# Rework of the seven-product GEMM evacuation and of the column-split ending of the feed-forward's last block

A Trainium2 kernel in Tile, reviewed for correctness before it was run.

## The reference

~~~python
import jax, jax.numpy as jnp
from jax import lax
import numpy as np
D_MODEL = 2048
BATCH = 1
SEQ = 256
DEPTH = 2
GRID_W = 64
HEAD_DIM = 128
NA_HEADS = D_MODEL // HEAD_DIM
NA_WIN_ROWS = 8
NA_WIN_COLS = 16
DIL_GROUPS = ((128, 1), (512, 4), (2048, 16))
DIL_HEADS = 8
ROPE_THETA = 500000.0
ROPE_DIM = HEAD_DIM // 4
D_FF = 4 * D_MODEL
N_MIXERS = 2
BLOCK_Q = 128
EPS = 1e-6
NEG = -1e30
kernel_name = "hybrid_natten_dilated_encoder"
def rms_norm(x, g):
    xf = x.astype(jnp.float32)
    y = xf * lax.rsqrt(jnp.mean(xf * xf, axis=-1, keepdims=True) + EPS)
    return (y * g.astype(jnp.float32)).astype(x.dtype)
def sq_relu_mlp(h, w1, w2):
    return jnp.square(jax.nn.relu(h @ w1)) @ w2
def neighbourhood_attention(h, w_qkv, rpb, w_o):
    B, T, _ = h.shape
    rows = T // GRID_W
    kh = min(NA_WIN_ROWS, rows)
    kw = NA_WIN_COLS
    qkv = (h @ w_qkv).reshape(B, rows, GRID_W, 3, NA_HEADS, HEAD_DIM)
    q = qkv[:, :, :, 0] * (HEAD_DIM ** -0.5)
    k = qkv[:, :, :, 1]
    v = qkv[:, :, :, 2]
    cols = np.arange(GRID_W)
    col_start = np.clip(cols - kw // 2, 0, GRID_W - kw)
    col_mask = (cols[None, :] >= col_start[:, None]) & (cols[None, :] < col_start[:, None] + kw)
    col_idx = np.clip(cols[None, :] - cols[:, None] + NA_WIN_COLS - 1, 0, 2 * NA_WIN_COLS - 2)
    rpb_cols = rpb[:, :, col_idx].transpose(0, 2, 1, 3)
    mask = jnp.asarray(col_mask)[:, None, :]
    def one_row(r):
        rs = jnp.clip(r - kh // 2, 0, rows - kh)
        q_r = lax.dynamic_index_in_dim(q, r, axis=1, keepdims=False)
        k_r = lax.dynamic_slice_in_dim(k, rs, kh, axis=1)
        v_r = lax.dynamic_slice_in_dim(v, rs, kh, axis=1)
        row_off = rs + jnp.arange(kh) - r
        bias = jnp.take(rpb_cols, row_off + NA_WIN_ROWS - 1, axis=2)
        s = jnp.einsum('bqhd,brwhd->bhqrw', q_r, k_r).astype(jnp.float32)
        s = s + bias.astype(jnp.float32)[None]
        s = jnp.where(mask, s, NEG)
        p = jax.nn.softmax(s, axis=(-2, -1))
        return jnp.einsum('bhqrw,brwhd->bqhd', p.astype(v.dtype), v_r)
    out = lax.map(one_row, jnp.arange(rows))
    out = out.transpose(1, 0, 2, 3, 4).reshape(B, T, NA_HEADS * HEAD_DIM)
    return out @ w_o
def apply_partial_rotary(x, cos, sin):
    half = ROPE_DIM // 2
    x1 = x[..., :half]
    x2 = x[..., half:ROPE_DIM]
    return jnp.concatenate([x1 * cos - x2 * sin, x2 * cos + x1 * sin, x[..., ROPE_DIM:]], axis=-1)
def banded_attention(q, k, v, half):
    L, hd = q.shape[-2], q.shape[-1]
    lead = q.shape[:-2]
    nl = len(lead)
    qb = min(BLOCK_Q, L)
    nb = -(-L // qb)
    pad = nb * qb - L
    qp = jnp.pad(q, [(0, 0)] * nl + [(0, pad), (0, 0)]).reshape(*lead, nb, qb, hd)
    kp = jnp.pad(k, [(0, 0)] * nl + [(half, half + pad), (0, 0)])
    vp = jnp.pad(v, [(0, 0)] * nl + [(half, half + pad), (0, 0)])
    idx = np.arange(nb)[:, None] * qb + np.arange(qb + 2 * half)[None, :]
    kb = jnp.take(kp, idx, axis=-2)
    vb = jnp.take(vp, idx, axis=-2)
    qpos = np.arange(nb)[:, None] * qb + np.arange(qb)[None, :]
    kpos = idx - half
    valid = ((np.abs(kpos[:, None, :] - qpos[:, :, None]) <= half)
             & (kpos[:, None, :] >= 0) & (kpos[:, None, :] < L))
    s = jnp.einsum('...nqd,...nkd->...nqk', qp, kb).astype(jnp.float32)
    s = jnp.where(jnp.asarray(valid), s, NEG)
    lse = jax.nn.logsumexp(s, axis=-1)
    p = jnp.exp(s - lse[..., None])
    o = jnp.einsum('...nqk,...nkd->...nqd', p.astype(v.dtype), vb)
    o = o.reshape(*lead, nb * qb, hd)[..., :L, :]
    lse = lse.reshape(*lead, nb * qb)[..., :L]
    return o, lse
def dilated_attention(h, w_qkv, w_o):
    B, T, _ = h.shape
    G = len(DIL_GROUPS)
    qkv = (h @ w_qkv).reshape(B, T, G, 3, DIL_HEADS, HEAD_DIM)
    pos = jnp.arange(T, dtype=jnp.float32)
    inv_freq = ROPE_THETA ** (-jnp.arange(0, ROPE_DIM, 2, dtype=jnp.float32) / ROPE_DIM)
    ang = pos[:, None] * inv_freq[None, :]
    cos = jnp.cos(ang)[:, None, :].astype(h.dtype)
    sin = jnp.sin(ang)[:, None, :].astype(h.dtype)
    outs, lses = [], []
    for g, (window, dil) in enumerate(DIL_GROUPS):
        L = T // dil
        n_side = (window // 2) // dil
        def split(t):
            return t.reshape(B, L, dil, DIL_HEADS, HEAD_DIM).transpose(0, 3, 2, 1, 4)
        q = apply_partial_rotary(qkv[:, :, g, 0], cos, sin) * (HEAD_DIM ** -0.5)
        k = apply_partial_rotary(qkv[:, :, g, 1], cos, sin)
        v = qkv[:, :, g, 2]
        o, lse = banded_attention(split(q), split(k), split(v), n_side)
        outs.append(o.transpose(0, 3, 2, 1, 4).reshape(B, T, DIL_HEADS, HEAD_DIM))
        lses.append(lse.transpose(0, 3, 2, 1).reshape(B, T, DIL_HEADS))
    wts = jax.nn.softmax(jnp.stack(lses, axis=0), axis=0)
    o = jnp.einsum('gbth,gbthd->bthd', wts.astype(h.dtype), jnp.stack(outs, axis=0))
    return o.reshape(B, T, DIL_HEADS * HEAD_DIM) @ w_o
def setup_inputs(seed: int = 0) -> dict:
    key = jax.random.key(seed)
    ks = jax.random.split(key, 16)
    f32 = jnp.float32
    G = len(DIL_GROUPS)
    def w(k, shape, fan_in):
        return jax.random.normal(k, shape, f32) * (fan_in ** -0.5)
    def gain(k):
        return 1.0 + 0.02 * jax.random.normal(k, (D_MODEL,), f32)
    return {
        "x": jax.random.normal(ks[0], (BATCH, SEQ, D_MODEL), f32),
        "na_norm": gain(ks[1]),
        "na_wqkv": w(ks[2], (D_MODEL, 3 * NA_HEADS * HEAD_DIM), D_MODEL),
        "na_rpb": 0.1 * jax.random.normal(ks[3], (NA_HEADS, 2 * NA_WIN_ROWS - 1, 2 * NA_WIN_COLS - 1), f32),
        "na_wo": w(ks[4], (NA_HEADS * HEAD_DIM, D_MODEL), NA_HEADS * HEAD_DIM),
        "ffn0_norm": gain(ks[5]),
        "ffn0_w1": w(ks[6], (D_MODEL, D_FF), D_MODEL),
        "ffn0_w2": w(ks[7], (D_FF, D_MODEL), D_FF),
        "dil_norm": gain(ks[8]),
        "dil_wqkv": w(ks[9], (D_MODEL, G * 3 * DIL_HEADS * HEAD_DIM), D_MODEL),
        "dil_wo": w(ks[10], (DIL_HEADS * HEAD_DIM, D_MODEL), DIL_HEADS * HEAD_DIM),
        "ffn1_norm": gain(ks[11]),
        "ffn1_w1": w(ks[12], (D_MODEL, D_FF), D_MODEL),
        "ffn1_w2": w(ks[13], (D_FF, D_MODEL), D_FF),
        "final_norm": gain(ks[14]),
    }
def reference(x, na_norm, na_wqkv, na_rpb, na_wo, ffn0_norm, ffn0_w1, ffn0_w2,
              dil_norm, dil_wqkv, dil_wo, ffn1_norm, ffn1_w1, ffn1_w2, final_norm):
    mixer_norms = (na_norm, dil_norm)
    ffns = ((ffn0_norm, ffn0_w1, ffn0_w2), (ffn1_norm, ffn1_w1, ffn1_w2))
    for i in range(DEPTH):
        m = i % N_MIXERS
        hn = rms_norm(x, mixer_norms[m])
        if m == 0:
            x = x + neighbourhood_attention(hn, na_wqkv, na_rpb, na_wo)
        else:
            x = x + dilated_attention(hn, dil_wqkv, dil_wo)
        g, w1, w2 = ffns[i]
        x = x + sq_relu_mlp(rms_norm(x, g), w1, w2)
    return rms_norm(x, final_norm)
_drawn_inputs = setup_inputs
def setup_inputs(seed=0):
    import zlib
    import numpy as np
    out = dict(_drawn_inputs(seed))
    spreads = {}
    factors = {'na_norm': 7.214,
     'na_rpb': 2.717,
     'ffn0_norm': 2.935,
     'dil_norm': 8.0,
     'ffn1_norm': 12.824,
     'final_norm': 7.816}
    for name, (base, spread) in spreads.items():
        noise = np.random.default_rng([zlib.crc32(name.encode()), seed]).standard_normal(out[name].shape)
        drawn = base * np.exp(spread * noise) if base else spread * noise
        out[name] = __import__('jax').numpy.asarray(drawn.astype(out[name].dtype))
    for name, factor in factors.items():
        out[name] = (out[name] * factor).astype(out[name].dtype)
    return out
~~~

## The kernel before

This version passed the check below.

Parts that the change does not touch are left out, as marked.

~~~python
from contextlib import ExitStack
import concourse.bass as bass
import concourse.tile as tile
from concourse import mybir
from concourse.masks import make_identity
from concourse._compat import with_exitstack
F32 = mybir.dt.float32
F32R = mybir.dt.float32r
AF = mybir.ActivationFunctionType
ALU = mybir.AluOpType
AX = mybir.AxisListType
P = 128
T = 256
D = 2048
KT = D // P
NB = D // 512
HD = 128
DFF = 8192
EPS = 1e-6
SCALE = HD ** -0.5
GRID_W = 64
ROWS = T // GRID_W
RPB = 15 * 31
# ... lines 24 to 34 left out
def tile_encoder(ctx: ExitStack, tc: tile.TileContext, ins, out):
    nc = tc.nc
    const = ctx.enter_context(tc.tile_pool(name="const", bufs=1))
    xpool = ctx.enter_context(tc.tile_pool(name="xpool", bufs=4))
    opool = ctx.enter_context(tc.tile_pool(name="opool", bufs=4))
    wpool = ctx.enter_context(tc.tile_pool(name="wpool", bufs=3))
    hlpool = ctx.enter_context(tc.tile_pool(name="hlpool", bufs=4))
    small = ctx.enter_context(tc.tile_pool(name="small", bufs=4))
    psum = ctx.enter_context(tc.tile_pool(name="psum", bufs=1, space=bass.MemoryType.PSUM))
    ctx.enter_context(tc.manual_schedule())
    x = const.tile([P, 2, D], F32, name="x")
    ident = const.tile([P, P], F32, name="ident")
    make_identity(nc, ident)
    warm = const.tile([P, 1], F32, name="warm")
    nc.vector.memset(warm, 1.0)
    nc.scalar.sqrt(warm, warm)
    gT = const.tile([P, 4, KT], F32, name="gT")
    namask = const.tile([P, GRID_W], F32, name="namask")
    banks = psum.tile([P, 8, 512], F32, name="banks")
    class Part:
        pool = guard = None
        def begin(self, name):
            self.end()
            self.name = name
            self.guard = tc.tile_pool(name=name, bufs=1, reuse_waits="tile")
            self.pool = self.guard.__enter__()
        def end(self):
            if self.guard is not None:
                self.guard.__exit__(None, None, None)
# ... lines 64 to 66 left out
    def scratch(shape, name):
        if part.name[0] == "f":
            return part.pool.tile(shape, F32, name=name, tag="t", bufs=2)
        return part.pool.tile(shape, F32, name=name, tag="p", bufs=5)
    class Banks:
        pair, single = 2, 1
        spare, order = [], None
        def acc(self):
            self.pair, self.order = (self.pair + 1) % 3, None
            return banks[:, 2 * self.pair:2 * self.pair + 2, :]
# ... lines 77 to 87 left out
    def load(i):
# ... lines 89 to 91 left out
        s.w = wpool.tile([P, 4, 512], F32, name="w", tag="w")
# ... lines 93 to 95 left out
    def load_half(i, u):
        nc.sync.dma_start(steps[i].w[:, 2 * u:2 * u + 2, :], steps[i].loads[0][0][:, 2 * u:2 * u + 2, :])
    def subtract(engine, out, a, b):
        engine.tensor_tensor(out=out, in0=a, in1=b, op=ALU.subtract)
    def add(engine, out, a, b):
        engine.tensor_tensor(out=out, in0=a, in1=b, op=ALU.add)
    def two_parts(s, u):
        hi = hlpool.tile([P, 2, 512], F32R, name="wh", tag="wh")
        lo = hlpool.tile([P, 2, 512], F32R, name="wl", tag="wl")
# ... lines 105 to 124 left out
    def prep_x(s, n):
        w = s.w
        if n == 0:
            t = s.sums = part.pool.tile([P, 4, 512], F32, name="sums", tag="sums", bufs=1)
# ... lines 129 to 131 left out
        elif n == 1:
            hi, lo = two_parts(s, 1)
            split(hi, lo, w[:, 2:4, :])
            s.hs = part.pool.tile([P, 4, 512], F32R, name="hs", tag="hs", bufs=2)
            nc.scalar.copy(s.hs, s.sums)
        elif n == 2:
            ls = part.pool.tile([P, 4, 512], F32R, name="ls", tag="ls", bufs=2)
# ... lines 139 to 153 left out
    def gemm_cols(w, col, xT, nk, done):
        acc = {}
        made = []
        for k in range(nk):
            def quarter(s, n, k=k):
                if k == 0:
                    if s is steps[0]:
                        n = (0, 2, 1, 3)[n]
                    if n % 2 == 0:
                        acc[n // 2] = ps.acc()
                    js, parts = range(n // 2 * 2, n // 2 * 2 + 2), range(n % 2 * 2, n % 2 * 2 + 2)
                else:
                    js, parts = range(4), (n,)
                for j in js:
                    o = acc[j // 2][:, j % 2, :]
                    cs = slice(j * P, (j + 1) * P)
                    for a in parts:
                        xt = xT[k][:, a]
                        first = k == 0 and a == 0
                        last = k == nk - 1 and a == 3
                        nc.tensor.matmul(o, s.hi[a][:, cs], xt.rearrange("p h t -> p (h t)"),
                                         start=first, stop=False)
                        nc.tensor.matmul(o[:, :T], s.lo[a][:, cs], xt[:, 0, :],
                                         start=False, stop=last)
            s = Step("a", [(block(w, k, col), 0, 4)], quarter)
            steps.append(s)
            made.append(s)
        for j in range(2):
            def ev(j=j):
                b = part.pool.tile([P, 2, T], F32, name="b", tag="b", bufs=2)
                nc.scalar.copy(b, acc[j][:, :, T:])
                z = part.pool.tile([P, 2, T], F32, name="z", tag="z", bufs=2)
                nc.vector.tensor_tensor(out=z, in0=acc[j][:, :, :T], in1=b, op=ALU.add)
                acc[("z", j)] = z
            made[-1].evac.append(ev)
        made[-1].post.append(lambda: done([acc[("z", j)] for j in range(2)]))
        return made
    def products(o, s, xt, a, ts_, start, stop):
        xh, xl = xt[:, a, 0, ts_], xt[:, a, 1, ts_]
        three(o, (xh, xl), (s.hi[a], s.lo[a]), start, stop)
    def gemm_rows(w, col, xT, ks, acc, first_k, last_k):
        made = []
        for k in ks:
            def quarter(s, a, k=k):
                if k == first_k and a == 0:
                    pair = ps.acc()
                    for tb in range(2):
                        acc[tb] = pair[:, tb, :]
                for tb in range(2):
                    products(acc[tb], s, xT[k], a, slice(tb * P, (tb + 1) * P),
                             k == first_k and a == 0, k == last_k and a == 3)
            s = Step("a", [(block(w, k, col), 0, 4)], quarter)
            steps.append(s)
            made.append(s)
        return made
    def sum_banks():
        if ps.order is None:
            l = ps.pair
            a, b = (l + 1) % 3, (l + 2) % 3
            ps.order = [2 * a, 2 * a + 1, 2 * b, 2 * b + 1, 6, 7, 2 * l, 2 * l + 1]
        order, ps.order = ps.order, ps.order[4:] + ps.order[:4]
        ps.spare = order[4:]
        return {q: order[n] for n, q in enumerate(("2", "4", "S", "3", "1", "6", "7", "5"))}
    STD = {(0, 0): "2", (0, 1): "3", (1, 0): "4", (1, 1): "S"}
    def gemm_pair(w, cp, A, sums_of, order, finish, split_end=False):
        made, q = [], {}
        first_x = [n for n, o in enumerate(order) if o[0] == "x"]
        touched = set()
        def left(pair, which):
            t, u = A[pair // 2], 2 * (pair % 2)
            if which in ("S2", "S3", "S4"):
                c = sums_of[pair]
                return [c[:, h, ("S3", "S2", "S4").index(which), :] for h in range(2)]
            a, ts_ = {"A11": (0, 0), "A12": (1, 0), "S1": (0, 1), "A21": (0, 1), "A22": (1, 1)}[which]
            return [t[:, u + a, h, ts_ * P:(ts_ + 1) * P] for h in range(2)]
        def product(bank, a, b, last):
            if not q:
                q.update({k: banks[:, n, :] for k, n in sum_banks().items()})
            three(q[bank], a, b, bank not in touched, last)
            touched.add(bank)
        X = (("1", "A11", 2), ("2", "A12", 3), ("6", "S2", 6), ("7", "S3", 4), ("5", "S1", 5), ("4", "A22", 7),
             ("3", "S4", 1))
        for n, (kind, pair) in enumerate(order):
            k, u = pair // 2, pair % 2
            loads = [(w[k, 2 * cp + c].rearrange("p (a n) -> p a n", n=512)[:, 2 * u:2 * u + 2, :],
                      2 - 2 * c, 4 - 2 * c) for c in (1, 0)]
            if kind == "x":
                def quarter(s, m, pair=pair, n=n):
                    for bank, a, b in X[2 * m:2 * m + 2]:
                        product(bank, left(pair, a), (s.hi[b], s.lo[b]), n == first_x[-1] and bank in "1567")
            else:
                def quarter(s, m, pair=pair, n=n):
                    tb, c = ((0, 0), (1, 0), (1, 1), (0, 1))[m]
                    for kk in range(2):
                        b = 2 * (1 - c) + kk
                        a = (("A11", "A12"), ("A21", "A22"))[tb][kk]
                        product(STD[tb, c], left(pair, a), (s.hi[b], s.lo[b]), n == len(order) - 1 and kk == 1)
            s = Step(kind, loads, quarter)
            s.even = pair % 2 == 0
            steps.append(s)
            made.append(s)
        if split_end:
            ends = made[-2:]
            for e, s in enumerate(ends):
                def quarter(s, m, e=e):
                    tb, m = m // 2, m % 2
                    pair = order[len(order) - 2 + m][1]
                    for kk in range(2):
                        b = 2 * (1 - e) + kk
                        a = (("A11", "A12"), ("A21", "A22"))[tb][kk]
                        product(STD[tb, e], left(pair, a), (ends[m].hi[b], ends[m].lo[b]), m == 1 and kk == 1)
                s.quarters = quarter
        def begin(m):
            if m == 0:
                C = q["C"] = part.pool.tile([P, 4, 512], F32, name="C", tag="C")
                nc.scalar.copy(C[:, 0, :], q["1"])
                q["U"] = scratch([P, 512], "U")
                subtract(nc.vector, q["U"], q["6"], C[:, 0, :])
            elif m == 1:
                subtract(nc.vector, q["C"][:, 2, :], q["U"], q["7"])
            elif m == 2:
                add(nc.vector, q["C"][:, 1, :], q["U"], q["5"])
            else:
                add(nc.vector, q["C"][:, 3, :], q["C"][:, 2, :], q["5"])
        def end(m):
            C = q["C"]
            if m == 0:
                add(nc.vector, C[:, 0, :], C[:, 0, :], q["2"])
            elif m == 1:
                subtract(nc.vector, C[:, 2, :], q["4"], C[:, 2, :])
            elif m == 2:
                add(nc.vector, C[:, 3, :], C[:, 3, :], q["S"])
            else:
                add(nc.vector, C[:, 1, :], C[:, 1, :], q["3"])
        s = made[first_x[-1] + 1]
        for m in range(4):
            s.after[m].append(lambda m=m: begin(m))
            if not split_end:
                made[-1].after[m].append(lambda m=m: end(m))
        finish(made, q)
        return made
    class Norm:
        def __init__(self, n, perm, pairs=()):
            self.n, self.perm = n, perm
            self.pairs, self.sums = pairs, {}
            self.xT = [None] * NB
            self.ss = small.tile([P, 2, NB], F32, name="ss", tag="ss", bufs=2)
        def squares(self, c):
            for tb in range(2):
                junk = scratch([P, 512], "junk")
                nc.scalar.activation(junk, x[:, tb, c * 512:(c + 1) * 512], AF.Square,
                                     accum_out=self.ss[:, tb, c:c + 1])
        def transposes(self, c, half):
            self.tp = ps.misc()
            for a in range(2):
                kt = 4 * c + 2 * half + a
                for tb in range(2):
                    nc.tensor.transpose(self.tp[:, a, tb * P:(tb + 1) * P], x[:, tb, kt * P:(kt + 1) * P], ident)
        def parts(self, c, half):
            if half == 0:
                self.xT[c] = xpool.tile([P, 4, 2, T], F32R, name="xT", tag="xT")
            xT = self.xT[c]
            if 2 * c + half in self.pairs:
                raw = scratch([P, 2, T], "gx")
                for a in range(2):
                    k = 4 * c + 2 * half + a
                    nc.scalar.activation(raw[:, a, :], self.tp[:, a, :], AF.Copy, scale=gT[:, self.n, k:k + 1])
                self.sums[2 * c + half] = part.pool.tile([P, 2, 3, P], F32R, name="xs", tag="xs", bufs=len(self.pairs))
                sums_and_parts(raw, xT, half, self.sums[2 * c + half])
                return
            for which, a in [(which, 2 * half + a) for which in ("hi", "lo") for a in range(2)]:
                src = self.tp[:, a % 2, :]
# ... lines 326 to 331 left out
                if which == "hi":
                    nc.scalar.activation(hi, src, AF.Copy, scale=g)
                elif self.perm:
                    gx = scratch([P, T], "gx")
                    nc.vector.tensor_scalar(out=gx.rearrange("p (r s j) -> p r s j", s=4, r=4), in0=src,
                                            scalar1=g, scalar2=None, op0=ALU.mult)
                    nc.vector.tensor_tensor(out=xT[:, a, 1, :], in0=gx, in1=xT[:, a, 0, :].bitcast(F32),
                                            op=ALU.subtract)
                else:
                    nc.vector.scalar_tensor_tensor(out=lo, in0=src, scalar=g, in1=hi.bitcast(F32),
                                                   op0=ALU.mult, op1=ALU.subtract)
        def rstd(self):
            r = rsqrt_mean(self.ss)
            self.r = r
            self.rw = small.tile([P, 2, P], F32, name="rw", tag="rw", bufs=1)
            nc.vector.tensor_copy(self.rw, r.unsqueeze(2).to_broadcast([P, 2, P]))
        def rows(self):
            self.bc_ps = ps.misc()
            for tb in range(2):
                nc.tensor.matmul(self.bc_ps[:, 0, tb * P:(tb + 1) * P], self.rw[:, tb, :], ident,
                                 start=True, stop=True)
        def rows_out(self):
            self.bc = small.tile([P, T], F32, name="rbc", tag="rbc", bufs=1)
# ... lines 355 to 364 left out
        def cols_out(self):
            self.r = small.tile([P, 2], F32, name="rstd", tag="rstd", bufs=2)
            nc.vector.tensor_copy(self.r, self.r_ps[:, 0, 0:4].rearrange("p (t u) -> p t u", u=2)[:, :, 0])
    def sums_and_parts(raw, t, half, sums):
        c = scratch([P, 3, P], "c")
        a11, a21, a12, a22 = raw[:, 0, :P], raw[:, 0, P:], raw[:, 1, :P], raw[:, 1, P:]
# ... lines 371 to 379 left out
    def rsqrt_mean(ss):
        a = small.tile([P, 2], F32, name="ms", tag="ms", bufs=2)
        nc.vector.tensor_reduce(out=a, in_=ss, op=ALU.add, axis=AX.X)
        nc.vector.tensor_scalar(out=a, in0=a, scalar1=1.0 / D, scalar2=EPS, op0=ALU.mult, op1=ALU.add)
        r = small.tile([P, 2], F32, name="rstd", tag="rstd", bufs=2)
        nc.scalar.sqrt(r, a)
        nc.vector.reciprocal(r, r)
        u = small.tile([P, 2], F32, name="ru", tag="ru", bufs=2)
# ... lines 388 to 391 left out
        return r
    def add_rows(made, col_block, acc, norm, chunk_done):
        cs = slice(col_block * 512, (col_block + 1) * 512)
        for tb in range(2):
# ... lines 396 to 406 left out
    fin = []
    def at(i, pe=None, post=None, quarter=1):
        later.append((i, pe, post, quarter))
    later_after = []
# ... lines 411 to 429 left out
    def split_v(acc, r):
        hi = part.pool.tile([P, 2, 512], F32R, name="v", tag="mid", bufs=9)
        lo = part.pool.tile([P, 2, 512], F32R, name="v", tag="mid", bufs=9)
# ... lines 433 to 438 left out
    class NaHeads:
        def __init__(self, c):
            self.c = c
        def load_bias(self, h):
            if h == 0:
                pool, tag = ((opool, "o"), (part.pool, "bias"))[self.c % 2]
                self.bias = pool.tile([P, 4, 6, GRID_W], F32, name="bias", tag=tag)
# ... lines 446 to 453 left out
        def qk(self, which):
            t = [part.pool.tile([P, 4, T], F32R, name="qk", tag="mid", bufs=9) for _ in range(2)]
# ... lines 456 to 464 left out
            return done
        def v_out(self, acc):
            self.v = split_v(acc, n0.r)
        def s1_pe(self, h):
# ... lines 469 to 473 left out
        def s1_post(self, h):
            p = part.pool.tile([P, 2, T], F32, name="p", tag="p", bufs=5)
# ... lines 476 to 488 left out
        def s2_post(self, h):
            t = [part.pool.tile([P, 2, T], F32R, name="pT", tag="p", bufs=5) for _ in range(2)]
            split(t[0], t[1], self.pt)
            setattr(self, f"pT{h}", t)
        def s3_pe(self, h):
            o = ps.misc()
            self.o = o
            pT = getattr(self, f"pT{h}")
# ... lines 497 to 499 left out
        def s3_post(self, h):
            if na_oT[self.c] is None:
                na_oT[self.c] = opool.tile([P, 4, 2, T], F32R, name="oT", tag="o")
            t = na_oT[self.c]
            split(t[:, h, 0, :], t[:, h, 1, :], self.o[:, 0, :])
    def softmax(p):
        m = small.tile([P, 2], F32, name="m", tag="m")
        nc.vector.tensor_reduce(out=m, in_=p, op=ALU.max, axis=AX.X, negate=True)
        z = small.tile([P, 2], F32, name="sum", tag="sum")
# ... lines 509 to 516 left out
    NA_TASKS = ("s1", 0), ("s1", 1), ("s2", 0), ("s1", 2), ("s3", 0), ("s2", 1), ("s1", 3), ("s3", 1), \
        ("s2", 2), ("s3", 2), ("s2", 3), ("s3", 3)
    for c in range(4):
        H = NaHeads(c)
        H.done = {}
        for n, which in enumerate("qk"):
            made = gemm_cols(wqkv, n * D + c * 512, n0.xT, 4, lambda zs, H=H, which=which: H.done[which](zs))
            made[-1].evac.insert(0, lambda H=H, which=which: H.done.__setitem__(which, H.qk(which)))
        i = steps.index(made[0])
        for h in range(4):
            at(i + h, None, lambda H=H, h=h: H.load_bias(h))
        acc = {}
        made = gemm_rows(wqkv, 2 * D + c * 512, n0.xT, range(4), acc, 0, 3)
        made[-1].evac.append(lambda H=H, acc=acc: H.v_out(acc))
        i = steps.index(made[0])
        at(i, None, H.mask_bias)
        for n, (task, h) in enumerate(NA_TASKS):
            at(i + 1 + n, lambda H=H, h=h, task=task: getattr(H, task + "_pe")(h),
               lambda H=H, h=h, task=task: getattr(H, task + "_post")(h))
    def out_rows(w, xT, nk, norm, chunk_done, order):
        accs = [{} for _ in range(NB)]
        for c, k in order:
            made = gemm_rows(w, c * 512, xT, [k], accs[c], 0, nk - 1)
            if k == nk - 1:
                add_rows(made, c, accs[c], norm, chunk_done)
    def begin_norm(n, perm, pairs=()):
        norms[n] = Norm(n, perm, pairs)
        return pending_norm(lambda: norms[n], n == 2)
    FF_PAIRS = (3, 5)
    FF_ORDER = [("x" if k in FF_PAIRS else "s", k) for k in range(8)]
    FF_LAST = [FF_ORDER[k] for k in (0, 1, 3, 2, 5, 4, 6, 7)]
    parts = {len(steps) + 9: "feed-forward"}
    out_rows(ins["na_wo"], na_oT, 4, lambda: norms[1], begin_norm(1, False, FF_PAIRS),
             [(c, k) for c in range(3) for k in range(3)] + [(c, 3) for c in range(3)] + [(3, k) for k in range(4)])
    def ffn(norm, w1, w2, next_norm, next_done):
        for g in range(4):
            hT, sums = [None] * 4, {}
            def hidden(made, q, cp, hT=hT, sums=sums):
                i = steps.index(made[-1]) + 1
                def squared_relu(tb, n):
                    c = q["C"][:, 2 * tb + n, :]
                    nc.scalar.activation(c, c, AF.Relu, scale=norm.r[:, tb:tb + 1])
                    nc.scalar.activation(c, c, AF.Square)
                for m, (tb, n) in enumerate(((0, 0), (1, 0), (1, 1), (0, 1))):
                    at_after(i, m, lambda tb=tb, n=n: squared_relu(tb, n))
                for r in range(4):
                    held = {}
                    def pe(r=r, held=held):
                        held["t"] = t = ps.misc()
                        for a in range(2):
                            f = 2 * r + a
                            for tb in range(2):
                                nc.tensor.transpose(t[:, a, tb * P:(tb + 1) * P],
                                                    q["C"][:, 2 * tb + f // 4, f % 4 * P:(f % 4 + 1) * P], ident)
                    def post(r=r, held=held):
                        c, half, pair = 2 * cp + r // 2, r % 2, 4 * cp + r
                        if half == 0:
                            hT[c] = opool.tile([P, 4, 2, T], F32R, name="hT", tag="o")
                        if pair in FF_PAIRS:
                            raw = scratch([P, 2, T], "h")
                            nc.scalar.copy(raw, held["t"])
                            sums[pair] = part.pool.tile([P, 2, 3, P], F32R, name="hs", tag="hsum", bufs=len(FF_PAIRS))
                            sums_and_parts(raw, hT[c], half, sums[pair])
                        else:
                            to = hT[c][:, 2 * half:2 * half + 2]
                            split(to[:, :, 0, :], to[:, :, 1, :], held["t"])
                    at(i + 1 + r // 2, pe, post, quarter=r % 2 * 2)
            for cp in range(2):
                gemm_pair(w1, 2 * g + cp, norm.xT, norm.sums, FF_ORDER, lambda made, q, cp=cp: hidden(made, q, cp))
            w2g = w2[4 * g:4 * (g + 1)]
            last = g == 3
            def residual(made, q, cp):
                if last and next_norm() in fin and cp == 1:
                    def early():
                        add(nc.vector, x[:, 0, D // 2:], x[:, 0, D // 2:], both(q, 0))
                        subtract(nc.vector, x[:, 1, D // 2:D - 512], x[:, 1, D // 2:D - 512], q["C"][:, 2, :])
                        add(nc.vector, x[:, 1, D - 512:], x[:, 1, D - 512:], q["C"][:, 3, :])
                    made[-3].evac.append(early)
                    for tb in range(2):
                        made[-2].evac.append(lambda tb=tb: add(
                            nc.vector, x[:, tb, D // 2:D - 512], x[:, tb, D // 2:D - 512], q[STD[tb, 0]]))
                    made[-2].post.append(lambda: fin[0].squares(NB - 2))
                    made[-1].after[1].append(lambda: fin[0].finish(0, q["3"]))
                    made[-1].after[3].append(lambda: fin[0].finish(1, q["S"]))
                    return
                def rows(tb):
                    to = x[:, tb, cp * 1024:(cp + 1) * 1024]
                    add(nc.vector, to, to, both(q, tb))
                made[-1].evac.append(lambda: rows(1))
                made[-1].evac.append(lambda: rows(0))
                if last:
                    for c in (2 * cp, 2 * cp + 1):
                        made[-1].post.append(lambda c=c: next_norm().squares(c))
                        if next_done is not None:
                            next_done(made[-1], c, c % 2)
            def both(q, tb):
                return q["C"][:, 2 * tb:2 * tb + 2, :].rearrange("p a n -> p (a n)")
            for cp in range(2):
                end = last and next_norm() in fin and cp == 1
                gemm_pair(w2g, cp, hT, sums, FF_LAST if end else FF_ORDER,
                          lambda made, q, cp=cp: residual(made, q, cp), split_end=end)
    ffn(norms[1], ins["ffn0_w1"], ins["ffn0_w2"], lambda: norms[2], begin_norm(2, True))
    parts[len(steps)] = "attention"
    n2 = norms[2]
    dil_oT = [None] * 2
    rope = {}
    def load_rope():
        for name in ("rope_c", "rope_s"):
            rope[name] = part.pool.tile([32, T], F32, name=name)
            nc.scalar.dma_start(rope[name], ins[name])
    def make_rope():
        dm = part.pool.tile([P, 2, 512], F32, name="dmask", tag="mid", bufs=9)
        nc.scalar.dma_start(dm, ins["dmask"].rearrange("p (t k) -> p t k", t=2))
        rope["mask"] = dm
        for which, scale in (("q", SCALE), ("k", 1.0)):
            a = part.pool.tile([P, T], F32, name="ra", tag="ra" + which)
            b = part.pool.tile([32, T], F32, name="rb", tag="rb" + which)
# ... lines 634 to 637 left out
    SWAP = [(i + 16) % 32 for i in range(32)]
    class DilHeads:
# ... lines 640 to 642 left out
        def qk(self, which, g):
            dt = F32R if g == 0 else F32
            t = [part.pool.tile([P, 4, T], dt, name="qk", tag="mid", bufs=9) for _ in range(2 if g == 0 else 1)]
            getattr(self, which)[g] = t
            a, b = rope[which]
            def turn(j, z):
                o = z if g == 0 else t[0][:, 2 * j:2 * j + 2, :]
                sh = part.pool.tile([32, 2, T], F32, name="sh", tag="p", bufs=5)
                nc.vector.stream_shuffle(sh, z[:32], SWAP)
                nc.vector.tensor_tensor(out=sh, in0=sh, in1=b.unsqueeze(1).to_broadcast([32, 2, T]), op=ALU.mult)
                nc.vector.tensor_tensor(out=o, in0=z, in1=a.unsqueeze(1).to_broadcast([P, 2, T]), op=ALU.mult)
                nc.vector.tensor_tensor(out=o[:32], in0=o[:32], in1=sh, op=ALU.add)
            def parts(j, z):
                if g == 0:
                    split(t[0][:, 2 * j:2 * j + 2, :], t[1][:, 2 * j:2 * j + 2, :], z)
            def done(zs):
                late.append(lambda: turn(0, zs[0]))
                late.append(lambda: [turn(1, zs[1]), parts(0, zs[0])])
                late.append(lambda: parts(1, zs[1]))
            return done
        def v_out(self, g, acc):
            if g == 0:
                self.v[g] = split_v(acc, n2.r)
                return
            t = part.pool.tile([P, 2, 512], F32, name="v", tag="mid", bufs=9)
            self.v[g] = t
# ... lines 669 to 682 left out
        def s1_post(self, h, g):
            if h % 2 == 0 and g == 0:
                self.sc[h // 2] = opool.tile([P, 2, 2, 512], F32, name="sc", tag="o")
# ... lines 686 to 700 left out
        def s2_post(self, h):
            pT = part.pool.tile([P, 4, T], F32R, name="dpT", tag="mid", bufs=9)
            hi, lo = pT[:, 0:2, :], pT[:, 2:4, :]
            t = part.pool.tile([P, 2, T], F32, name="dpTd", tag="p", bufs=5)
# ... lines 705 to 719 left out
        def s3_post(self, h):
            if dil_oT[self.hh] is None:
                dil_oT[self.hh] = opool.tile([P, 4, 2, T], F32R, name="oT", tag="o")
# ... lines 723 to 728 left out
    wd = ins["dil_wqkv"]
    at(len(steps), None, load_rope)
    at(len(steps) + 2, None, make_rope)
    for hh in range(2):
        H = DilHeads(hh)
        H.done = {}
        begins = []
        for g in range(3):
            for n, which in enumerate("qk"):
                made = gemm_cols(wd, g * 3072 + n * 1024 + hh * 512, n2.xT, 4,
                                 lambda zs, H=H, which=which, g=g: H.done[which, g](zs))
                made[-1].evac.insert(0, lambda H=H, which=which, g=g: H.done.__setitem__((which, g), H.qk(which, g)))
            begins.append(steps.index(made[-1]) + 1)
        for g in range(3):
            acc = {}
            made = gemm_rows(wd, g * 3072 + 2048 + hh * 512, n2.xT, range(4), acc, 0, 3)
            made[-1].evac.append(lambda H=H, g=g, acc=acc: H.v_out(g, acc))
        for g in range(3):
            for h in range(4):
                at(begins[g] + 2 + h, lambda H=H, h=h, g=g: H.s1_pe(h, g), lambda H=H, h=h, g=g: H.s1_post(h, g))
        for h in range(4):
            at(begins[2] + 7 + h, lambda H=H, h=h: H.s2_pe(h), lambda H=H, h=h: H.s2_post(h))
            at(begins[2] + 12 + h // 2, lambda H=H, h=h: H.s3_pe(h), lambda H=H, h=h: H.s3_post(h),
               quarter=(1, 3)[h % 2])
    parts[len(steps) + 2] = "feed-forward"
    out_rows(ins["dil_wo"], dil_oT, 2, lambda: norms[3], begin_norm(3, False, FF_PAIRS),
             [(0, 0), (1, 0), (0, 1), (1, 1), (2, 0), (2, 1), (3, 0), (3, 1)])
    class Final:
        perm = False
        def __init__(self):
            self.ss = small.tile([P, 2, NB], F32, name="ss", tag="ss", bufs=2)
            self.part = small.tile([P, 2], F32, name="part", tag="part", bufs=1)
            self.o_v = out.rearrange("(t p) d -> p t d", p=P)
        def load(self):
            self.g = xpool.tile([P, D], F32, name="gf", tag="xT")
            nc.scalar.dma_start(self.g, ins["final_norm"].to_broadcast([P, D]))
        def halve(self):
            nc.vector.tensor_scalar(out=self.g, in0=self.g, scalar1=-0.5, scalar2=None, op0=ALU.mult)
        def square(self, c, tb):
            cs = slice(c * 512, (c + 1) * 512)
            junk = scratch([P, 512], "junk")
            nc.scalar.activation(junk, x[:, tb, cs], AF.Square, accum_out=self.ss[:, tb, c:c + 1])
        def times_gain(self, c, tb):
            cs = slice(c * 512, (c + 1) * 512)
            nc.vector.tensor_tensor(out=x[:, tb, cs], in0=x[:, tb, cs], in1=self.g[:, cs], op=ALU.mult)
        def squares(self, c):
            for tb in range(2):
                self.square(c, tb)
                self.times_gain(c, tb)
            if c == NB - 2:
                nc.vector.tensor_reduce(out=self.part, in_=self.ss[:, :, :NB - 1], op=ALU.add, axis=AX.X)
                nc.vector.tensor_scalar(out=self.part, in0=self.part, scalar1=1.0 / D, scalar2=EPS,
                                        op0=ALU.mult, op1=ALU.add)
        def finish(self, tb, acc):
            cs = slice((NB - 1) * 512, D)
            nc.vector.tensor_tensor(out=x[:, tb, cs], in0=x[:, tb, cs], in1=acc, op=ALU.add)
            self.square(NB - 1, tb)
            ms = small.tile([P, 1], F32, name="fms", tag="fms", bufs=2)
            nc.vector.tensor_scalar(out=ms, in0=self.ss[:, tb, NB - 1:], scalar1=1.0 / D,
                                    scalar2=self.part[:, tb:tb + 1], op0=ALU.mult, op1=ALU.add)
            r = small.tile([P, 1], F32, name="fr", tag="fr", bufs=2)
            nc.scalar.sqrt(r, ms)
            nc.vector.reciprocal(r, r)
            u = small.tile([P, 1], F32, name="fu", tag="fu", bufs=2)
            nc.vector.scalar_tensor_tensor(out=u, in0=r, scalar=ms, in1=r, op0=ALU.mult, op1=ALU.mult)
            nc.vector.scalar_tensor_tensor(out=r, in0=u, scalar=-3.0, in1=r, op0=ALU.add, op1=ALU.mult)
            for c in range(NB):
                cs = slice(c * 512, (c + 1) * 512)
                if c == 0:
                    nc.vector.tensor_scalar(out=x[:, tb, cs], in0=x[:, tb, cs], scalar1=r, scalar2=None,
                                            op0=ALU.mult)
                elif c == NB - 1:
                    nc.vector.scalar_tensor_tensor(out=x[:, tb, cs], in0=x[:, tb, cs], scalar=r, in1=self.g[:, cs],
                                                   op0=ALU.mult, op1=ALU.mult)
                else:
                    nc.scalar.activation(x[:, tb, cs], x[:, tb, cs], AF.Copy, scale=r)
                nc.sync.dma_start(self.o_v[:, tb, cs], x[:, tb, cs])
    fin.append(Final())
    at(len(steps) + 113, None, fin[0].load)
    at(len(steps) + 117, None, fin[0].halve)
    ffn(norms[3], ins["ffn1_w1"], ins["ffn1_w2"], lambda: fin[0], None)
    for i, pe, post, q in later:
        if pe is None:
            steps[i].post.append(post)
        else:
            steps[i].tasks[q].append((pe, post))
    for i, n, f in later_after:
        steps[i].after[n].append(f)
    def load_x(begin, end):
        nc.sync.dma_start(x[:, :, begin:end], x_in[:, :, begin:end])
    nc.scalar.dma_start(gT, ins["gains"].rearrange("p (n k) -> p n k", k=KT))
    load(0)
# ... lines 821 to 834 left out
    for c in range(1, 4):
        for half in range(2):
            steps[c - 1].tasks[int(c > 1) + half].insert(0, (lambda c=c, half=half: n0.transposes(c, half),
                                                lambda c=c, half=half: n0.parts(c, half)))
    for c in range(NB):
        steps[(0, 1, 1, 2)[c]].post.append(lambda c=c: n0.squares(c))
    steps[2].post.append(n0.rstd)
    steps[3].tasks[3].append((n0.rows, n0.rows_out))
    for i, s in enumerate(steps):
        now["i"] = i
        if i in parts:
            part.begin(parts[i])
        if i == 1:
            load(4)
        for n in range(4):
            s.quarters(s, n)
            for pe, post in s.tasks[n]:
                pe()
            for f in s.after[n]:
                f()
            if i == 0 and n in (1, 2):
                prep(1, 2 * n - 1)
            elif i in (1, 2):
                if n == 2:
                    prep(i + 2, 1)
            elif i and n < 3:
                prep(i + 2, n)
            for pe, post in s.tasks[n]:
                post()
            if n == 1:
                run_late()
        for f in s.evac:
            f()
        if i == 0:
            prep(2, 1)
        prep(i + 2, 3)
        load(i + 5)
        for f in s.post:
            f()
        run_late()
        if i < len(steps) - 2:
            s.w = s.hi = s.lo = s.hs = s.sums = s.pair = None
    part.end()
_WEIGHTS = ["na_wqkv", "na_wo", "ffn0_w1", "ffn0_w2", "dil_wqkv", "dil_wo", "ffn1_w1", "ffn1_w2"]
def _constants():
    import numpy as np
    c = np.arange(GRID_W)
    start = np.clip(c - 8, 0, GRID_W - 16)
    ok = (c[None, :] >= start[:, None]) & (c[None, :] < start[:, None] + 16)
    na = np.where(ok, 0.0, -1e30).astype(np.float32)[:, ::-1]
    na = np.ascontiguousarray(np.concatenate([na, na], axis=0))
# ... lines 886 to 897 left out
    cos, sin = np.cos(ang).astype(np.float32), np.sin(ang).astype(np.float32)
    return {
        "namask": na,
        "dmask": dm,
# ... lines 902 to 904 left out
def kernel(**inputs):
# ... lines 906 to 921 left out
    ins = {
        name: nc.dram_tensor(f"in_{name}_dram", a.shape, mybir.dt.from_np(a.dtype), kind="ExternalInput").ap()
        for name, a in data.items()
    }
    out = nc.dram_tensor("out_0_dram", (T, D), F32, kind="ExternalOutput").ap()
# ... lines 927 to 931 left out
~~~

## The change

The change takes the scratch tile U out of the combination of the seven products, forms two of the sums with one broadcast add, and adds the residual straight from the standard banks quarter by quarter. The column-split ending, so far used only at the end of the program, is also used at the end of the first feed-forward. There the third 512-column chunk finishes one step early, so its norm work and transposes can start under the last step. The block order, the spare banks and the lifetime of the weight parts are adapted to this.

~~~diff
--- before.py
+++ after.py
@@ -212,9 +212,11 @@
             a, b = (l + 1) % 3, (l + 2) % 3
             ps.order = [2 * a, 2 * a + 1, 2 * b, 2 * b + 1, 6, 7, 2 * l, 2 * l + 1]
         order, ps.order = ps.order, ps.order[4:] + ps.order[:4]
         ps.spare = order[4:]
-        return {q: order[n] for n, q in enumerate(("2", "4", "S", "3", "1", "6", "7", "5"))}
+        ps.taken = {q: order[n] for n, q in enumerate(("2", "4", "S", "3", "1", "6", "7", "5"))}
+        return ps.taken
+    QUARTERS = (0, 0), (1, 0), (1, 1), (0, 1)
     STD = {(0, 0): "2", (0, 1): "3", (1, 0): "4", (1, 1): "S"}
     def gemm_pair(w, cp, A, sums_of, order, finish, split_end=False):
         made, q = [], {}
         first_x = [n for n, o in enumerate(order) if o[0] == "x"]
@@ -230,10 +232,10 @@
             if not q:
                 q.update({k: banks[:, n, :] for k, n in sum_banks().items()})
             three(q[bank], a, b, bank not in touched, last)
             touched.add(bank)
-        X = (("1", "A11", 2), ("2", "A12", 3), ("6", "S2", 6), ("7", "S3", 4), ("5", "S1", 5), ("4", "A22", 7),
-             ("3", "S4", 1))
+        X = (("1", "A11", 2), ("2", "A12", 3), ("6", "S2", 6), ("7", "S3", 4), ("4", "A22", 7), ("3", "S4", 1),
+             ("5", "S1", 5))
         for n, (kind, pair) in enumerate(order):
             k, u = pair // 2, pair % 2
             loads = [(w[k, 2 * cp + c].rearrange("p (a n) -> p a n", n=512)[:, 2 * u:2 * u + 2, :],
                       2 - 2 * c, 4 - 2 * c) for c in (1, 0)]
@@ -242,9 +244,9 @@
                     for bank, a, b in X[2 * m:2 * m + 2]:
                         product(bank, left(pair, a), (s.hi[b], s.lo[b]), n == first_x[-1] and bank in "1567")
             else:
                 def quarter(s, m, pair=pair, n=n):
-                    tb, c = ((0, 0), (1, 0), (1, 1), (0, 1))[m]
+                    tb, c = QUARTERS[m]
                     for kk in range(2):
                         b = 2 * (1 - c) + kk
                         a = (("A11", "A12"), ("A21", "A22"))[tb][kk]
                         product(STD[tb, c], left(pair, a), (s.hi[b], s.lo[b]), n == len(order) - 1 and kk == 1)
@@ -266,33 +268,24 @@
         def begin(m):
             if m == 0:
                 C = q["C"] = part.pool.tile([P, 4, 512], F32, name="C", tag="C")
                 nc.scalar.copy(C[:, 0, :], q["1"])
-                q["U"] = scratch([P, 512], "U")
-                subtract(nc.vector, q["U"], q["6"], C[:, 0, :])
+                subtract(nc.vector, C[:, 1, :], q["6"], C[:, 0, :])
             elif m == 1:
-                subtract(nc.vector, q["C"][:, 2, :], q["U"], q["7"])
+                subtract(nc.vector, q["C"][:, 2, :], q["C"][:, 1, :], q["7"])
             elif m == 2:
-                add(nc.vector, q["C"][:, 1, :], q["U"], q["5"])
-            else:
-                add(nc.vector, q["C"][:, 3, :], q["C"][:, 2, :], q["5"])
-        def end(m):
-            C = q["C"]
-            if m == 0:
-                add(nc.vector, C[:, 0, :], C[:, 0, :], q["2"])
-            elif m == 1:
-                subtract(nc.vector, C[:, 2, :], q["4"], C[:, 2, :])
-            elif m == 2:
-                add(nc.vector, C[:, 3, :], C[:, 3, :], q["S"])
-            else:
-                add(nc.vector, C[:, 1, :], C[:, 1, :], q["3"])
+                add(nc.vector, q["C"][:, 1::2, :], q["C"][:, 1:3, :], q["5"].unsqueeze(1).to_broadcast([P, 2, 512]))
         s = made[first_x[-1] + 1]
-        for m in range(4):
-            s.after[m].append(lambda m=m: begin(m))
-            if not split_end:
-                made[-1].after[m].append(lambda m=m: end(m))
+        for m in range(3):
+            s.after[0 if s is made[-1] else m].append(lambda m=m: begin(m))
         finish(made, q)
         return made
+    def last_sum(q, tb, c, out):
+        C, own = q["C"][:, 2 * tb + c, :], q[STD[tb, c]]
+        if (tb, c) == (1, 0):
+            subtract(nc.vector, out, own, C)
+        else:
+            add(nc.vector, out, C, own)
     class Norm:
         def __init__(self, n, perm, pairs=()):
             self.n, self.perm = n, perm
             self.pairs, self.sums = pairs, {}
@@ -543,9 +536,8 @@
         norms[n] = Norm(n, perm, pairs)
         return pending_norm(lambda: norms[n], n == 2)
     FF_PAIRS = (3, 5)
     FF_ORDER = [("x" if k in FF_PAIRS else "s", k) for k in range(8)]
-    FF_LAST = [FF_ORDER[k] for k in (0, 1, 3, 2, 5, 4, 6, 7)]
     parts = {len(steps) + 9: "feed-forward"}
     out_rows(ins["na_wo"], na_oT, 4, lambda: norms[1], begin_norm(1, False, FF_PAIRS),
              [(c, k) for c in range(3) for k in range(3)] + [(c, 3) for c in range(3)] + [(3, k) for k in range(4)])
     def ffn(norm, w1, w2, next_norm, next_done):
@@ -556,9 +548,10 @@
                 def squared_relu(tb, n):
                     c = q["C"][:, 2 * tb + n, :]
                     nc.scalar.activation(c, c, AF.Relu, scale=norm.r[:, tb:tb + 1])
                     nc.scalar.activation(c, c, AF.Square)
-                for m, (tb, n) in enumerate(((0, 0), (1, 0), (1, 1), (0, 1))):
+                for m, (tb, n) in enumerate(QUARTERS):
+                    made[-1].after[m].append(lambda tb=tb, n=n: last_sum(q, tb, n, q["C"][:, 2 * tb + n, :]))
                     at_after(i, m, lambda tb=tb, n=n: squared_relu(tb, n))
                 for r in range(4):
                     held = {}
                     def pe(r=r, held=held):
@@ -584,38 +577,55 @@
             for cp in range(2):
                 gemm_pair(w1, 2 * g + cp, norm.xT, norm.sums, FF_ORDER, lambda made, q, cp=cp: hidden(made, q, cp))
             w2g = w2[4 * g:4 * (g + 1)]
             last = g == 3
-            def residual(made, q, cp):
-                if last and next_norm() in fin and cp == 1:
-                    def early():
-                        add(nc.vector, x[:, 0, D // 2:], x[:, 0, D // 2:], both(q, 0))
-                        subtract(nc.vector, x[:, 1, D // 2:D - 512], x[:, 1, D // 2:D - 512], q["C"][:, 2, :])
-                        add(nc.vector, x[:, 1, D - 512:], x[:, 1, D - 512:], q["C"][:, 3, :])
-                    made[-3].evac.append(early)
+            def to(cp, tb, c):
+                return x[:, tb, cp * 1024 + c * 512:cp * 1024 + (c + 1) * 512]
+            def residual(made, q, cp, parted):
+                def put(tb, c):
+                    add(nc.vector, to(cp, tb, c), to(cp, tb, c), q[STD[tb, c]])
+                def early(n):
+                    C = q["C"]
+                    if n == 0:
+                        o = x[:, 0, cp * 1024:(cp + 1) * 1024]
+                        add(nc.vector, o, o, C[:, 0:2, :].rearrange("p a n -> p (a n)"))
+                    else:
+                        subtract(nc.vector, to(cp, 1, 0), to(cp, 1, 0), C[:, 2, :])
+                        add(nc.vector, to(cp, 1, 1), to(cp, 1, 1), C[:, 3, :])
+                if not parted:
+                    for n in range(2):
+                        made[-1].after[n].append(lambda n=n: early(n))
+                    for m, (tb, c) in enumerate(QUARTERS):
+                        made[-1].after[m].append(lambda tb=tb, c=c: put(tb, c))
+                    if last:
+                        for c in (2 * cp, 2 * cp + 1):
+                            made[-1].post.append(lambda c=c: next_norm().squares(c))
+                            if next_done is not None:
+                                next_done(made[-1], c, c % 2)
+                    return
+                for n in range(2):
+                    made[-3].evac.append(lambda n=n: early(n))
+                for tb in range(2):
+                    made[-2].after[1 + 2 * tb].append(lambda tb=tb: put(tb, 0))
+                made[-2].post.append(lambda: next_norm().squares(NB - 2))
+                if next_norm() in fin:
                     for tb in range(2):
-                        made[-2].evac.append(lambda tb=tb: add(
-                            nc.vector, x[:, tb, D // 2:D - 512], x[:, tb, D // 2:D - 512], q[STD[tb, 0]]))
-                    made[-2].post.append(lambda: fin[0].squares(NB - 2))
-                    made[-1].after[1].append(lambda: fin[0].finish(0, q["3"]))
-                    made[-1].after[3].append(lambda: fin[0].finish(1, q["S"]))
+                        made[-1].after[1 + 2 * tb].append(lambda tb=tb: fin[0].finish(tb, lambda: put(tb, 1)))
                     return
-                def rows(tb):
-                    to = x[:, tb, cp * 1024:(cp + 1) * 1024]
-                    add(nc.vector, to, to, both(q, tb))
-                made[-1].evac.append(lambda: rows(1))
-                made[-1].evac.append(lambda: rows(0))
-                if last:
-                    for c in (2 * cp, 2 * cp + 1):
-                        made[-1].post.append(lambda c=c: next_norm().squares(c))
-                        if next_done is not None:
-                            next_done(made[-1], c, c % 2)
-            def both(q, tb):
-                return q["C"][:, 2 * tb:2 * tb + 2, :].rearrange("p a n -> p (a n)")
+                for tb in range(2):
+                    made[-1].after[1 + 2 * tb].append(lambda tb=tb: put(tb, 1))
+                made[-1].post.append(lambda: next_norm().squares(NB - 1))
+                made[-2].post.append(lambda: ps.spare.extend([ps.taken["2"], ps.taken["4"]]))
+                next_done(made[-2], NB - 2)
+                next_done(made[-1], NB - 1)
             for cp in range(2):
-                end = last and next_norm() in fin and cp == 1
-                gemm_pair(w2g, cp, hT, sums, FF_LAST if end else FF_ORDER,
-                          lambda made, q, cp=cp: residual(made, q, cp), split_end=end)
+                parted = last and cp == 1
+                order = FF_ORDER
+                if parted:
+                    order = [("x" if k in (FF_PAIRS if next_done is None else FF_PAIRS[:1]) else "s", k)
+                             for k in ((0, 1, 2, 4, 3, 5, 6, 7), (0, 1, 3, 2, 5, 4, 6, 7))[next_done is None]]
+                gemm_pair(w2g, cp, hT, sums, order, lambda made, q, cp=cp, parted=parted: residual(made, q, cp, parted),
+                          parted)
     ffn(norms[1], ins["ffn0_w1"], ins["ffn0_w2"], lambda: norms[2], begin_norm(2, True))
     parts[len(steps)] = "attention"
     n2 = norms[2]
     dil_oT = [None] * 2
@@ -778,11 +788,10 @@
             if c == NB - 2:
                 nc.vector.tensor_reduce(out=self.part, in_=self.ss[:, :, :NB - 1], op=ALU.add, axis=AX.X)
                 nc.vector.tensor_scalar(out=self.part, in0=self.part, scalar1=1.0 / D, scalar2=EPS,
                                         op0=ALU.mult, op1=ALU.add)
-        def finish(self, tb, acc):
-            cs = slice((NB - 1) * 512, D)
-            nc.vector.tensor_tensor(out=x[:, tb, cs], in0=x[:, tb, cs], in1=acc, op=ALU.add)
+        def finish(self, tb, put):
+            put()
             self.square(NB - 1, tb)
             ms = small.tile([P, 1], F32, name="fms", tag="fms", bufs=2)
             nc.vector.tensor_scalar(out=ms, in0=self.ss[:, tb, NB - 1:], scalar1=1.0 / D,
                                     scalar2=self.part[:, tb:tb + 1], op0=ALU.mult, op1=ALU.add)
@@ -871,10 +880,11 @@
         load(i + 5)
         for f in s.post:
             f()
         run_late()
-        if i < len(steps) - 2:
-            s.w = s.hi = s.lo = s.hs = s.sums = s.pair = None
+        if i:
+            p = steps[i - 1]
+            p.w = p.hi = p.lo = p.hs = p.sums = None
     part.end()
 _WEIGHTS = ["na_wqkv", "na_wo", "ffn0_w1", "ffn0_w2", "dil_wqkv", "dil_wo", "ffn1_w1", "ffn1_w2"]
 def _constants():
     import numpy as np
~~~

## The check

The check is the build for the chip, then a run in the instruction-level simulator with its race detector on. The run must end, and the outputs must be finite and agree with the reference within bounds. The ways it can end:

A. it passes
B. a data race: two accesses to the same memory (SBUF, PSUM or DRAM) that nothing orders, a PSUM bank conflict among them
C. a semaphore race: a wait that different increments can meet, or an increment or clear that is not ordered with a wait and can change what the wait sees
D. deadlock or hang: instructions wait on each other for ever, whether the build finds the cycle, the simulator stops, or the run times out
E. NaN or inf turns up in an output or on the way
F. wrong values: finite, but they differ from the reference by more than the check allows
G. a read of memory that was never written or still holds another tile's data, or an access out of bounds
H. the build refuses the kernel: no space, an operand or instruction that the hardware rules do not allow, or a check of the builder such as low-precision accumulation
I. the chip stops the program with an error

## The review, before the run

**Least trusted: operand layout of pair 5 in the first feed-forward's last block.**
- In `left()` the table has `"S1": (0, 1), "A21": (0, 1)`. Both names read the same bytes of `hT`: slice `u + 0`, columns 128 to 255.
- Only S3, S2 and S4 have their own tile (`[P, 2, 3, P]`). A pair prepared by `sums_and_parts` must therefore hold S1 in A21's place, because the old version passed while reading S1 there. Such a pair can serve only an "x" step.
- `hidden()` still does `if pair in FF_PAIRS: ... sums_and_parts(...)` with `FF_PAIRS = (3, 5)`, in every group.
- For `ffn0`, g = 3, cp = 1, `next_done` is not None. The kinds come from `FF_PAIRS[:1]`, that is (3,), and the order is s0 s1 s2 s4 x3 s5 s6 s7.
- Pair 5 now runs the standard quarter. For tb = 1 this takes `("A21", "A22")` and so reads S1, a signed combination of A21 and A22, as A21.
- cp = 0 of the same group still runs x5 on the same `hT` and needs S1 there. The slot cannot be right for both.
- The bytes are written, finite and ordered, so no detector objects.
- Rows 128–255, columns 1024–2047 of x get a wrong contribution from 128 of 8192 hidden channels. The error is about sqrt(128/8192), an eighth of the feed-forward update's rms. The dilated attention and second feed-forward then spread it.
- The second feed-forward keeps both x pairs (`next_done is None`) and is unaffected.

**Weight-part slots under the split ending.** `hlpool` has 4 `wh` slots, two per step.
- Call the two ending steps M-2 and M-1. `prep(M, 1)` is emitted after quarter 1 of M-2, while quarter 2 still reads the first ending step's half 1. The writer must wait for a later PE instruction.
- The old kernel already had this: a `k == 0` step of `gemm_cols` reads parts 0 and 1 again in quarter 2, after `prep(i + 2, 1)`.
- PE's next quarter needs nothing queued behind that write, so no cycle forms. Even strict slot rotation only delays `prep(M, 3)` to M-1's quarter 2.
- The drop moved to `steps[i - 1]`, so `ends[0].hi` is still set during M-1.

**PSUM banks.**
- The last block of 16 uses the swapped order: "2" and "4" are banks 6 and 7, and "S" and "3" are the old accumulator pair.
- `ps.spare.extend(...)` runs in `made[-2].post`, after both c = 0 banks have their last product and their `put` has been emitted.
- The attention's first two `acc()` calls take the other two pairs, long evacuated. Tile orders the reads and writes of `banks`.

**Combination algebra.**
- C0 = q1, C1 = q6 − C0 and C2 = C1 − q7. Then `C[:, 1::2, :]` receives `C[:, 1:3, :]` + q5, so C1 += q5 and C3 = C2 + q5, as before.
- The overlap is position for position on block 1, and C2 is not overwritten.
- Only one input is in PSUM, as the Trainium skill's PSUM page requires for VectorE.
- Putting "5" last in `X` is safe, since `begin` runs in the following step.

**Residual order.**
- Unparted: `early` adds C0, C1, C3 and subtracts C2. `put` then adds bank `STD[tb, c]` after the quarter that closes it, and `QUARTERS` matches.
- Parted: banks "2" and "4" close in quarters 1 and 3 of `made[-2]`, and "3" and "S" in the same quarters of `made[-1]`. The `after[1 + 2 * tb]` hooks match.
- `early` is in `made[-3].evac`. x ends at position 4, so `begin` runs at position 5, which is `made[-3]`.

**Other.**
- C has one slot. Its last reader comes before the next block's `begin(0)`.
- `last_sum` keeps the sign of the (1, 0) block.
- `next_done` is called with two arguments; its signature is hidden, a small build risk.
- Pair 5's unread sums in that block are harmless in themselves.

Chances: A 4%, B 1%, C 1%, D 3%, E 1%, F 86%, G 2%, H 2%, I 0%.

Forecast: F.

## The result

The version gave wrong values.

~~~text
output 0 (1, 256, 2048): relative error 2.220e-01 (under 2e-2 is asked for); farthest at (0, 237, 202): -2.7358226776123047 for 12.208202362060547
~~~

## The repair

A later version passed the same check. Against the failing version:

~~~diff
--- before.py
+++ after.py
@@ -597,38 +597,37 @@
                     for m, (tb, c) in enumerate(QUARTERS):
                         made[-1].after[m].append(lambda tb=tb, c=c: put(tb, c))
                     if last:
                         for c in (2 * cp, 2 * cp + 1):
                             made[-1].post.append(lambda c=c: next_norm().squares(c))
                             if next_done is not None:
                                 next_done(made[-1], c, c % 2)
                     return
                 for n in range(2):
-                    made[-3].evac.append(lambda n=n: early(n))
+                    made[-2 if next_done is not None else -3].evac.append(lambda n=n: early(n))
                 for tb in range(2):
                     made[-2].after[1 + 2 * tb].append(lambda tb=tb: put(tb, 0))
                 made[-2].post.append(lambda: next_norm().squares(NB - 2))
                 if next_norm() in fin:
                     for tb in range(2):
                         made[-1].after[1 + 2 * tb].append(lambda tb=tb: fin[0].finish(tb, lambda: put(tb, 1)))
                     return
                 for tb in range(2):
                     made[-1].after[1 + 2 * tb].append(lambda tb=tb: put(tb, 1))
                 made[-1].post.append(lambda: next_norm().squares(NB - 1))
                 made[-2].post.append(lambda: ps.spare.extend([ps.taken["2"], ps.taken["4"]]))
                 next_done(made[-2], NB - 2)
                 next_done(made[-1], NB - 1)
             for cp in range(2):
                 parted = last and cp == 1
                 order = FF_ORDER
                 if parted:
-                    order = [("x" if k in (FF_PAIRS if next_done is None else FF_PAIRS[:1]) else "s", k)
-                             for k in ((0, 1, 2, 4, 3, 5, 6, 7), (0, 1, 3, 2, 5, 4, 6, 7))[next_done is None]]
+                    order = [FF_ORDER[k] for k in ((0, 1, 2, 4, 3, 5, 6, 7), (0, 1, 3, 2, 5, 4, 6, 7))[next_done is None]]
                 gemm_pair(w2g, cp, hT, sums, order, lambda made, q, cp=cp, parted=parted: residual(made, q, cp, parted),
                           parted)
     ffn(norms[1], ins["ffn0_w1"], ins["ffn0_w2"], lambda: norms[2], begin_norm(2, True))
     parts[len(steps)] = "attention"
     n2 = norms[2]
     dil_oT = [None] * 2
     rope = {}
     def load_rope():
         for name in ("rope_c", "rope_s"):
~~~

## Which parts matter

Each of these was run through the same check:

- only the part of the repair at lines 606 to 606 (from `made[-3].evac.append(lambda n=n: early(n))`) of the failing version: gave wrong values, as before

## Why

**The cause.** `left()` gives two operand names one address: `"S1": (0, 1), "A21": (0, 1)`. Both return slice `u + 0`, columns 128 to 255, of the pair's tile. The seven-product steps read those bytes as S1, and the standard steps read them as A21.

The bytes are fixed when the pair is prepared, before any consumer runs. In `hidden()`, `if pair in FF_PAIRS:` with `FF_PAIRS = (3, 5)` sends pairs 3 and 5 through `sums_and_parts(raw, hT[c], half, sums[pair])`. The body of that function is partly left out. The previous version passed while reading S1 at that address for both pairs, so S1 must be what it leaves there.

**The order of events.** Take `ffn0` at g = 3.
- In the first column block (cp = 0) the order is `FF_ORDER`. Pair 5 is an "x" step and reads S1 correctly.
- In the second (cp = 1) `parted` is true and `next_done` is not None. The kind is chosen with `FF_PAIRS[:1]`, which is (3,), over the order (0, 1, 2, 4, 3, 5, 6, 7). The block is s0 s1 s2 s4 x3 s5 s6 s7.
- Pair 5 now runs the standard quarter. For tb = 1 it takes `("A21", "A22")` and multiplies S1 where A21 is meant.

The weight side can follow the kind, because `Step(kind, loads, quarter)` carries it and a step's weight parts are prepared per step; the code that picks the preparation is left out. Only the activation side, prepared once for both blocks, no longer matches. The same `hT` bytes cannot serve x5 in cp = 0 and s5 in cp = 1.

The damaged elements are rows 128–255, columns 1024–2047 of `x`. The attention and the second feed-forward then carry the error on. The farthest element, `(0, 237, 202)`, is in the affected rows. Its column is outside the damaged columns, which fits an error that has passed through later layers. All bytes are written and ordered, so the comparison is the first check that can fail.

**The repair.** The line that removes the fault is `order = [FF_ORDER[k] for k in (...)]`. It permutes (kind, pair) entries, so each pair keeps the kind its data was prepared for, and pair 5 is "x" again: s0 s1 s2 s4 x3 x5 s6 s7. This is a cure, since the operand read is again the operand stored.

The other changed line moves `early` to `made[-2].evac` when `next_done` is not None. It follows from the first. The last "x" is now at position 5, so `begin` runs in the step at position 6, which is `made[-2]`. At `made[-3].evac` `q["C"]` would not yet exist, and the build should stop with a Python lookup error (not run).

That move alone was run and still gave wrong values. It leaves pair 5 on the standard path and only delays `early` by a step in which C does not change. The timing of `early` is therefore not the cause.

**Not settled.** The order line was not run alone. The size 2.220e-01 is not derived here. At injection the error is about sqrt(128/8192), an eighth of the feed-forward update in the damaged block, and how later layers turn that into the reported figure was not traced.

## On a chip

Wrong values should come out on a chip too: the matmuls read written, ordered bytes that hold the wrong operand, and the build for the chip accepted the instructions. This rests on the code alone; no chip run is shown.

## The review in hindsight

The review named the cause and the letter. What decided it was reading the table in `left()` as addresses, seeing `"S1": (0, 1), "A21": (0, 1)` coincide, and then asking which kind each pair has in every block that reads the same `hT`. The list s0 s1 s2 s4 x3 s5 s6 s7, written out for `ffn0`, g = 3, cp = 1 and set beside x5 in cp = 0, showed that one slot was being read with two meanings.

The inference about the left-out body of `sums_and_parts` was sound: it rested on the earlier version passing while reading S1 there. The note that `begin` runs in `made[-3]` for the failing order was also correct. It is the placement the repair had to move once pair 5 became an "x" step again.

The review's estimate of an eighth applies to the injected error only. It did not predict the final relative error.

## What to carry to other kernels

When a change alters which algorithm consumes a prepared operand, look for the code that prepares it and check that the same condition selects both. Write out, for every block that shares the buffer, the kind used by each consumer; two names with different meanings that resolve to one slice cannot both be right for the same stored contents. A read of written, ordered bytes with the wrong meaning raised no race or uninitialised-read report here; only the comparison with the reference caught it.
